# PEER layers: even two-bank split of the 640 token columns in the three-pass matmuls, with the PSUM readers changed to match

A Trainium2 kernel in raw Bass, reviewed for correctness before it was run.

## The reference

~~~python
import math
import jax, jax.numpy as jnp
from jax import lax
import numpy as np
D_MODEL = 1024
BATCH = 1
SEQ = 128
DEPTH = 2
DEC_BATCH = 1
DEC_SEQ = 512
PAST_LEN = 128
GRID_W = 64
N_SSD = (DEPTH + 1) // 2
N_GDN = DEPTH // 2
CHUNK = 64
CONV_K = 3
EPS = 1e-6
SSD_INNER = 2 * D_MODEL
SSD_HEAD_DIM = 64
SSD_HEADS = SSD_INNER // SSD_HEAD_DIM
SSD_GROUPS = 4
SSD_HPG = SSD_HEADS // SSD_GROUPS
SSD_STATE = 128
SSD_GN = SSD_GROUPS * SSD_STATE
SSD_CONV_DIM = SSD_INNER + 2 * SSD_GN
SSD_PROJ = SSD_INNER + SSD_CONV_DIM + 2 * SSD_HEADS
GDN_HEADS = 8
GDN_DK = 128
GDN_DV = 256
GDN_QK = GDN_HEADS * GDN_DK
GDN_VW = GDN_HEADS * GDN_DV
GDN_CONV_DIM = 2 * GDN_QK + GDN_VW
GDN_PROJ = GDN_CONV_DIM + GDN_VW + 4 * GDN_HEADS
PEER_HEADS = 8
N_KEYS = 128
N_EXPERTS = N_KEYS * N_KEYS
PEER_TOPK = 16
PEER_DKEY = 256
PEER_HALF = PEER_DKEY // 2
PEER_BLOCK = 128
kernel_name = "bidir_ssd_deltanet_peer_diffusion_step"
def rmsnorm(x, g):
    xf = x.astype(jnp.float32)
    xf = xf * lax.rsqrt(jnp.mean(xf * xf, axis=-1, keepdims=True) + EPS)
    return (xf * g.astype(jnp.float32)).astype(x.dtype)
def adaln(x, g, shift, scale):
    return rmsnorm(x, g) * (1 + scale) + shift
def l2norm(x):
    return x * lax.rsqrt(jnp.sum(x * x, axis=-1, keepdims=True) + EPS)
def short_conv(x, w):
    pad = CONV_K // 2
    n = x.shape[1]
    xp = jnp.pad(x, ((0, 0), (pad, pad), (0, 0)))
    return sum(xp[:, t:t + n] * w[t] for t in range(CONV_K))
def grid_pos_embed(n, dtype):
    rows = n // GRID_W
    r = jnp.repeat(jnp.arange(rows, dtype=jnp.float32), GRID_W)
    col = jnp.tile(jnp.arange(GRID_W, dtype=jnp.float32), rows)
    quarter = D_MODEL // 4
    omega = 1.0 / (10000.0 ** (jnp.arange(quarter, dtype=jnp.float32) / quarter))
    def enc(p):
        ang = p[:, None] * omega[None, :]
        return jnp.concatenate([jnp.sin(ang), jnp.cos(ang)], axis=-1)
    return jnp.concatenate([enc(r), enc(col)], axis=-1).astype(dtype)
def ssd_scan(x, dt, a, bm, cm, s0):
    b, n, G, R, P = x.shape
    N = bm.shape[-1]
    nc = n // CHUNK
    x = x.reshape(b, nc, CHUNK, G, R, P)
    dt = dt.reshape(b, nc, CHUNK, G, R)
    bm = bm.reshape(b, nc, CHUNK, G, N)
    cm = cm.reshape(b, nc, CHUNK, G, N)
    acs = jnp.cumsum(dt * a, axis=2)
    xdt = x * dt[..., None]
    idx = jnp.arange(CHUNK)
    tril = (idx[:, None] >= idx[None, :])[:, :, None, None]
    lmat = jnp.exp(jnp.where(tril, acs[:, :, :, None] - acs[:, :, None], -jnp.inf))
    cb = jnp.einsum('bcign,bcjgn->bcijg', cm, bm)
    y_in = jnp.einsum('bcijgr,bcjgrp->bcigrp', cb[..., None] * lmat, xdt)
    xw = xdt * jnp.exp(acs[:, :, -1:] - acs)[..., None]
    e_acs = jnp.exp(acs)
    dec = jnp.exp(acs[:, :, -1])
    def step(s, inp):
        xw_c, b_c, c_c, e_c, d_c = inp
        y_c = jnp.einsum('bign,bgrpn->bigrp', c_c, s) * e_c[..., None]
        s = s * d_c[..., None, None] + jnp.einsum('bjgn,bjgrp->bgrpn', b_c, xw_c)
        return s, y_c
    seqs = tuple(jnp.moveaxis(t, 1, 0) for t in (xw, bm, cm, e_acs, dec))
    s_fin, y_x = lax.scan(step, s0, seqs)
    y = y_in + jnp.moveaxis(y_x, 0, 1)
    return y.reshape(b, n, G, R, P), s_fin
def gdn_scan(q, k, v, beta, g, s0):
    b, n, H, DK = q.shape
    DV = v.shape[-1]
    nc = n // CHUNK
    def to_chunks(t):
        t = t.reshape((b, nc, CHUNK) + t.shape[2:])
        return jnp.moveaxis(t, 2, 3)
    q, k, v, beta, g = (to_chunks(t) for t in (q, k, v, beta, g))
    gc = jnp.cumsum(g, axis=-1)
    idx = jnp.arange(CHUNK)
    incl = idx[:, None] >= idx[None, :]
    strict = idx[:, None] > idx[None, :]
    decay = jnp.exp(jnp.where(incl, gc[..., :, None] - gc[..., None, :], -jnp.inf))
    kb = k * beta[..., None]
    vb = v * beta[..., None]
    m = jnp.where(strict, jnp.einsum('bnhid,bnhjd->bnhij', kb, k) * decay, 0.0)
    eye = jnp.eye(CHUNK, dtype=m.dtype)
    tmat = lax.linalg.triangular_solve(m + eye, jnp.broadcast_to(eye, m.shape), left_side=True, lower=True)
    u = tmat @ vb
    w = tmat @ (kb * jnp.exp(gc)[..., None])
    a_qk = jnp.where(incl, jnp.einsum('bnhid,bnhjd->bnhij', q, k) * decay, 0.0)
    qg = q * jnp.exp(gc)[..., None]
    kg = k * jnp.exp(gc[..., -1:] - gc)[..., None]
    glast = jnp.exp(gc[..., -1])
    def step(s, inp):
        u_c, w_c, a_c, qg_c, kg_c, gl_c = inp
        v_new = u_c - w_c @ s
        o_c = qg_c @ s + a_c @ v_new
        s = s * gl_c[..., None, None] + jnp.swapaxes(kg_c, -1, -2) @ v_new
        return s, o_c
    seqs = tuple(jnp.moveaxis(t, 1, 0) for t in (u, w, a_qk, qg, kg, glast))
    s_fin, o = lax.scan(step, s0, seqs)
    o = jnp.moveaxis(jnp.moveaxis(o, 0, 1), 3, 2).reshape(b, n, H, DV)
    return o, s_fin
def ssd_mixer(h, w_in, conv_w, conv_b, dt_bias, a_log, d_skip, norm_g, w_out, s0_f, s0_b):
    f32 = jnp.float32
    b, n, _ = h.shape
    proj = h @ w_in
    z = proj[..., :SSD_INNER]
    xbc = proj[..., SSD_INNER:SSD_INNER + SSD_CONV_DIM]
    dt_raw = proj[..., SSD_INNER + SSD_CONV_DIM:]
    xbc = jax.nn.silu(short_conv(xbc, conv_w) + conv_b).astype(f32)
    xs = xbc[..., :SSD_INNER].reshape(b, n, SSD_GROUPS, SSD_HPG, SSD_HEAD_DIM)
    bm = xbc[..., SSD_INNER:SSD_INNER + SSD_GN].reshape(b, n, SSD_GROUPS, SSD_STATE)
    cm = xbc[..., SSD_INNER + SSD_GN:].reshape(b, n, SSD_GROUPS, SSD_STATE)
    dt = jax.nn.softplus(dt_raw.astype(f32).reshape(b, n, 2, SSD_GROUPS, SSD_HPG)
                         + dt_bias.astype(f32).reshape(2, SSD_GROUPS, SSD_HPG))
    a = -jnp.exp(a_log.astype(f32)).reshape(2, SSD_GROUPS, SSD_HPG)
    st = (b, SSD_GROUPS, SSD_HPG, SSD_HEAD_DIM, SSD_STATE)
    y_f, s_f = ssd_scan(xs, dt[:, :, 0], a[0], bm, cm, s0_f.astype(f32).reshape(st))
    y_b, s_b = ssd_scan(xs[:, ::-1], dt[:, ::-1, 1], a[1], bm[:, ::-1], cm[:, ::-1], s0_b.astype(f32).reshape(st))
    y = y_f + y_b[:, ::-1] + xs * d_skip.astype(f32).reshape(SSD_GROUPS, SSD_HPG, 1)
    y = rmsnorm(y.reshape(b, n, SSD_INNER) * jax.nn.silu(z.astype(f32)), norm_g)
    out = y.astype(h.dtype) @ w_out
    hs = (b, SSD_HEADS, SSD_HEAD_DIM, SSD_STATE)
    return out, s_f.reshape(hs).astype(h.dtype), s_b.reshape(hs).astype(h.dtype)
def gdn_mixer(h, w_in, conv_w, dt_bias, a_log, norm_g, w_out, s0_f, s0_b):
    f32 = jnp.float32
    b, n, _ = h.shape
    proj = h @ w_in
    qkv = jax.nn.silu(short_conv(proj[..., :GDN_CONV_DIM], conv_w)).astype(f32)
    z = proj[..., GDN_CONV_DIM:GDN_CONV_DIM + GDN_VW].astype(f32).reshape(b, n, GDN_HEADS, GDN_DV)
    ab = proj[..., GDN_CONV_DIM + GDN_VW:].astype(f32).reshape(b, n, 2, 2, GDN_HEADS)
    q = l2norm(qkv[..., :GDN_QK].reshape(b, n, GDN_HEADS, GDN_DK)) * (GDN_DK ** -0.5)
    k = l2norm(qkv[..., GDN_QK:2 * GDN_QK].reshape(b, n, GDN_HEADS, GDN_DK))
    v = qkv[..., 2 * GDN_QK:].reshape(b, n, GDN_HEADS, GDN_DV)
    beta = jax.nn.sigmoid(ab[:, :, 0])
    g = -jnp.exp(a_log.astype(f32)) * jax.nn.softplus(ab[:, :, 1] + dt_bias.astype(f32))
    o_f, s_f = gdn_scan(q, k, v, beta[:, :, 0], g[:, :, 0], s0_f.astype(f32))
    o_b, s_b = gdn_scan(q[:, ::-1], k[:, ::-1], v[:, ::-1], beta[:, ::-1, 1], g[:, ::-1, 1], s0_b.astype(f32))
    o = rmsnorm(o_f + o_b[:, ::-1], norm_g) * jax.nn.silu(z)
    out = o.reshape(b, n, GDN_VW).astype(h.dtype) @ w_out
    return out, s_f.astype(h.dtype), s_b.astype(h.dtype)
def peer(h, w_q, keys, u_tab, v_tab):
    b, n, D = h.shape
    xt = h.reshape(-1, PEER_BLOCK, D)
    def block(xb):
        t = xb.shape[0]
        q = (xb @ w_q).reshape(t, PEER_HEADS, 2, PEER_HALF)
        s = jnp.einsum('thsk,shnk->thsn', q, keys).astype(jnp.float32)
        sv, si = lax.top_k(s, PEER_TOPK)
        comb = (sv[:, :, 0, :, None] + sv[:, :, 1, None, :]).reshape(t, PEER_HEADS, PEER_TOPK * PEER_TOPK)
        cv, ci = lax.top_k(comb, PEER_TOPK)
        i1 = jnp.take_along_axis(si[:, :, 0], ci // PEER_TOPK, axis=-1)
        i2 = jnp.take_along_axis(si[:, :, 1], ci % PEER_TOPK, axis=-1)
        eid = (i1 * N_KEYS + i2).reshape(t, PEER_HEADS * PEER_TOPK)
        gate = jax.nn.softmax(cv, axis=-1).reshape(t, PEER_HEADS * PEER_TOPK)
        u = jnp.take(u_tab, eid, axis=0)
        act = jax.nn.gelu(jnp.einsum('td,ted->te', xb, u).astype(jnp.float32), approximate=False) * gate
        vv = jnp.take(v_tab, eid, axis=0)
        return jnp.einsum('te,ted->td', act.astype(xb.dtype), vv)
    return lax.map(block, xt).reshape(b, n, D)
def setup_inputs(seed: int = 0) -> dict:
    key = jax.random.key(seed)
    ks = jax.random.split(key, 32)
    D = D_MODEL
    def nrm(i, shape, s):
        return jax.random.normal(ks[i], shape, jnp.float32) * s
    def uni(i, shape, lo, hi):
        return jax.random.uniform(ks[i], shape, jnp.float32, lo, hi)
    def dt_bias(i, shape):
        dt = jnp.exp(uni(i, shape, math.log(1e-3), math.log(1e-1)))
        return dt + jnp.log(-jnp.expm1(-dt))
    ssd_st = (DEC_BATCH, N_SSD, SSD_HEADS, SSD_HEAD_DIM, SSD_STATE)
    gdn_st = (DEC_BATCH, N_GDN, GDN_HEADS, GDN_DK, GDN_DV)
    return {
        "x_prompt": nrm(0, (BATCH, SEQ, D), 1.0),
        "x_sample": nrm(1, (DEC_BATCH, DEC_SEQ, D), 1.0),
        "c": nrm(2, (DEC_BATCH, D), 1.0),
        "state_ssd_fwd": nrm(3, ssd_st, 0.02),
        "state_ssd_bwd": nrm(4, ssd_st, 0.02),
        "state_gdn_fwd": nrm(5, gdn_st, 0.1),
        "state_gdn_bwd": nrm(6, gdn_st, 0.1),
        "c_ctx": nrm(7, (D,), 1.0),
        "w_mod": nrm(8, (DEPTH, D, 6 * D), 0.5 * D ** -0.5),
        "b_mod": nrm(9, (DEPTH, 6 * D), 0.02),
        "norm_mix_g": 1.0 + nrm(10, (DEPTH, D), 0.02),
        "norm_ffn_g": 1.0 + nrm(11, (DEPTH, D), 0.02),
        "ssd_w_in": nrm(12, (N_SSD, D, SSD_PROJ), D ** -0.5),
        "ssd_conv_w": nrm(13, (N_SSD, CONV_K, SSD_CONV_DIM), CONV_K ** -0.5),
        "ssd_conv_b": nrm(14, (N_SSD, SSD_CONV_DIM), 0.02),
        "ssd_dt_bias": dt_bias(15, (N_SSD, 2, SSD_HEADS)),
        "ssd_a_log": jnp.log(uni(16, (N_SSD, 2, SSD_HEADS), 1.0, 16.0)),
        "ssd_d": 1.0 + nrm(17, (N_SSD, SSD_HEADS), 0.02),
        "ssd_norm_g": 1.0 + nrm(18, (N_SSD, SSD_INNER), 0.02),
        "ssd_w_out": nrm(19, (N_SSD, SSD_INNER, D), SSD_INNER ** -0.5),
        "gdn_w_in": nrm(20, (N_GDN, D, GDN_PROJ), D ** -0.5),
        "gdn_conv_w": nrm(21, (N_GDN, CONV_K, GDN_CONV_DIM), CONV_K ** -0.5),
        "gdn_dt_bias": dt_bias(22, (N_GDN, 2, GDN_HEADS)),
        "gdn_a_log": jnp.log(uni(23, (N_GDN, 2, GDN_HEADS), 1.0, 16.0)),
        "gdn_norm_g": 1.0 + nrm(24, (N_GDN, GDN_DV), 0.02),
        "gdn_w_out": nrm(25, (N_GDN, GDN_VW, D), GDN_VW ** -0.5),
        "peer_w_q": nrm(26, (DEPTH, D, PEER_HEADS * PEER_DKEY), D ** -0.5),
        "peer_keys": nrm(27, (DEPTH, 2, PEER_HEADS, N_KEYS, PEER_HALF), PEER_HALF ** -0.5),
        "peer_u": nrm(28, (DEPTH, N_EXPERTS, D), D ** -0.5),
        "peer_v": nrm(29, (DEPTH, N_EXPERTS, D), 0.5),
        "final_norm_g": 1.0 + nrm(30, (D,), 0.02),
    }
def reference(x_prompt, x_sample, c, state_ssd_fwd, state_ssd_bwd, state_gdn_fwd, state_gdn_bwd, c_ctx,
              w_mod, b_mod, norm_mix_g, norm_ffn_g,
              ssd_w_in, ssd_conv_w, ssd_conv_b, ssd_dt_bias, ssd_a_log, ssd_d, ssd_norm_g, ssd_w_out,
              gdn_w_in, gdn_conv_w, gdn_dt_bias, gdn_a_log, gdn_norm_g, gdn_w_out,
              peer_w_q, peer_keys, peer_u, peer_v, final_norm_g):
    xp = x_prompt
    xs = x_sample + grid_pos_embed(x_sample.shape[1], x_sample.dtype)[None]
    bp = xp.shape[0]
    ssd_f, ssd_b, gdn_f, gdn_b = [], [], [], []
    for i in range(DEPTH):
        mod_p = jnp.split((jax.nn.silu(c_ctx) @ w_mod[i] + b_mod[i])[None, None, :], 6, axis=-1)
        mod_s = jnp.split((jax.nn.silu(c) @ w_mod[i] + b_mod[i])[:, None, :], 6, axis=-1)
        hp = adaln(xp, norm_mix_g[i], mod_p[0], mod_p[1])
        hs = adaln(xs, norm_mix_g[i], mod_s[0], mod_s[1])
        j = i // 2
        if i % 2 == 0:
            prm = (ssd_w_in[j], ssd_conv_w[j], ssd_conv_b[j], ssd_dt_bias[j], ssd_a_log[j], ssd_d[j], ssd_norm_g[j], ssd_w_out[j])
            z0 = jnp.zeros((bp, SSD_HEADS, SSD_HEAD_DIM, SSD_STATE), xp.dtype)
            mp, sf, sb = ssd_mixer(hp, *prm, z0, z0)
            ms, _, _ = ssd_mixer(hs, *prm, state_ssd_fwd[:, j], state_ssd_bwd[:, j])
            ssd_f.append(sf)
            ssd_b.append(sb)
        else:
            prm = (gdn_w_in[j], gdn_conv_w[j], gdn_dt_bias[j], gdn_a_log[j], gdn_norm_g[j], gdn_w_out[j])
            z0 = jnp.zeros((bp, GDN_HEADS, GDN_DK, GDN_DV), xp.dtype)
            mp, sf, sb = gdn_mixer(hp, *prm, z0, z0)
            ms, _, _ = gdn_mixer(hs, *prm, state_gdn_fwd[:, j], state_gdn_bwd[:, j])
            gdn_f.append(sf)
            gdn_b.append(sb)
        xp = xp + mod_p[2] * mp
        xs = xs + mod_s[2] * ms
        hp = adaln(xp, norm_ffn_g[i], mod_p[3], mod_p[4])
        hs = adaln(xs, norm_ffn_g[i], mod_s[3], mod_s[4])
        xp = xp + mod_p[5] * peer(hp, peer_w_q[i], peer_keys[i], peer_u[i], peer_v[i])
        xs = xs + mod_s[5] * peer(hs, peer_w_q[i], peer_keys[i], peer_u[i], peer_v[i])
    y_prompt = rmsnorm(xp, final_norm_g)
    y_sample = rmsnorm(xs, final_norm_g)
    new_state_ssd_fwd = jnp.stack(ssd_f, axis=1)
    new_state_ssd_bwd = jnp.stack(ssd_b, axis=1)
    new_state_gdn_fwd = jnp.stack(gdn_f, axis=1)
    new_state_gdn_bwd = jnp.stack(gdn_b, axis=1)
    return (y_prompt, y_sample, new_state_ssd_fwd, new_state_ssd_bwd, new_state_gdn_fwd, new_state_gdn_bwd)
_drawn_inputs = setup_inputs
def setup_inputs(seed=0):
    import zlib
    import numpy as np
    out = dict(_drawn_inputs(seed))
    spreads = {}
    factors = {'state_ssd_fwd': 8.0,
     'state_ssd_bwd': 7.258,
     'state_gdn_fwd': 4.361,
     'state_gdn_bwd': 3.677,
     'norm_ffn_g': 3.251,
     'ssd_d': 8.0,
     'ssd_norm_g': 3.955,
     'gdn_norm_g': 70.432,
     'final_norm_g': 2.753}
    for name, (base, spread) in spreads.items():
        noise = np.random.default_rng([zlib.crc32(name.encode()), seed]).standard_normal(out[name].shape)
        drawn = base * np.exp(spread * noise) if base else spread * noise
        out[name] = __import__('jax').numpy.asarray(drawn.astype(out[name].dtype))
    for name, factor in factors.items():
        out[name] = (out[name] * factor).astype(out[name].dtype)
    return out
~~~

## The kernel before

This version passed the check below.

Parts that the change does not touch are left out, as marked.

~~~python
from contextlib import ExitStack
import concourse.bass as bass
import numpy as np
from concourse import mybir
ALU = mybir.AluOpType
ACT = mybir.ActivationFunctionType
AX = mybir.AxisListType
F32 = mybir.dt.float32
U32 = mybir.dt.uint32
F16 = mybir.dt.float16
F32R = mybir.dt.float32r
P = 128
D = 1024
KT = D // P
CTX, LAT = 128, 512
T = CTX + LAT
NC = T // P
SEG = ((0, LAT), (LAT, T))
CTXC = NC - 1
DEPTH = 2
EPS = 1e-6
NEG = -1.0e30
SLOT = 1024
NSLOT = 4
SG, SR, SP_, SN = 4, 8, 64, 128
SH = SG * SR
SXT = SR * SP_ // P
SCONV = SXT + 2
STILES = SCONV + SXT
SINNER = SH * SP_
GH, GDK, GDV = 8, 128, 256
GVT = GDV // P
GCONV = 2 + GVT
GTILES = GCONV + GVT
LEVELS = 7
PH, NK, TOPK, PHALF = 8, 128, 16, 128
NE = NK * NK
EB = 2
NB = NK // EB
CONSTS = ("ident", "ones", "tri_f", "tri_b", "neg_f", "neg_b", "sneg_f", "sneg_b", "iota")
def constants():
    r, c = np.arange(P)[:, None], np.arange(P)[None, :]
    out = {
        "ident": r == c,
        "ones": np.ones((P, P)),
        "tri_f": r <= c,
        "tri_b": r >= c,
        "neg_f": np.where(c >= r, 0.0, NEG),
        "neg_b": np.where(c <= r, 0.0, NEG),
        "sneg_f": np.where(c < r, 0.0, NEG),
        "sneg_b": np.where(c > r, 0.0, NEG),
        "iota": c + 0 * r,
    }
    return np.ascontiguousarray(np.stack([out[n] for n in CONSTS], 1).astype(np.float32))
def level_masks():
    r, c = np.arange(P)[:, None], np.arange(P)[None, :]
    low = [(r // s % 2 == 1) & (c // s == r // s - 1) for s in (1 << n for n in range(LEVELS))]
    return np.stack([np.stack(low, 1), np.stack([m.T for m in low], 1)], 1).astype(np.float32)
class Slots:
    def __init__(self, sem, order):
        self.ready = [sem(f"psum{s}_ready") for s in range(NSLOT)]
        self.free = [sem(f"psum{s}_free") for s in range(NSLOT)]
        self.per = [0] * NSLOT
        self.at = {}
        for key, slot in order:
            self.at[key] = (slot, self.per[slot])
            self.per[slot] += 1
    def slot(self, key):
        return self.at[key][0]
    def credit(self, engine):
        for s in range(NSLOT):
            if self.per[s]:
                engine.sem_inc(self.free[s], 1)
    def claim(self, pe, key, i=0):
        s, n = self.at[key]
        pe.wait_ge(self.free[s], i * self.per[s] + n + 1)
    def wait(self, engine, key, i=0):
        s, n = self.at[key]
        engine.wait_ge(self.ready[s], i * self.per[s] + n + 1)
class Core:
    def __init__(self, nc, ctx, dram):
        self.nc, self.dram = nc, dram
        def sb(name, shape, dtype=F32):
            return ctx.enter_context(nc.sbuf_tensor(name, shape, dtype))
        self.x = sb("residual", [P, KT, T])
        self.h = None
        self.const = sb("consts", [P, len(CONSTS), P])
        self.mod = sb("modulation", [P, DEPTH, 6, KT, 2])
        self.gains = sb("norm_gains", [P, 2 * DEPTH + 1, KT, 2])
        self.ps = ctx.enter_context(nc.psum_tensor("psum", [P, NSLOT, SLOT], F32))
    def hidden(self, ctx, name):
        self.h = ctx.enter_context(self.nc.sbuf_tensor(name, [P, KT, T], F32))
    def c(self, name):
        return self.const[:, CONSTS.index(name), :]
    def stage(self, ctx, name):
        nc = self.nc
        sems = []
        def clear():
            nc.clear_and_free_semaphores(sems)
            nc.all_engine_barrier()
        ctx.callback(clear)
        def sb(label, shape, dtype=F32):
            return ctx.enter_context(nc.sbuf_tensor(f"{name}_{label}", shape, dtype))
        def sem(label):
            sems.append(nc.alloc_semaphore(f"{name}_{label}"))
            return sems[-1]
        return sb, sem
def one(ap, i):
    return ap[:, bass.ds(i, 1)]
def both(nc, out, lhsT, rhs, start, stop):
    nc.tensor.matmul(out[:, 0:LAT], lhsT, rhs[:, 0:LAT], start=start, stop=stop)
    return nc.tensor.matmul(out[:, LAT:T], lhsT, rhs[:, LAT:T], start=start, stop=stop)
def bcast(ap, axis, shape):
    return ap.unsqueeze(axis).to_broadcast(shape)
def load_phase(k):
    nc, d = k.nc, k.dram
    with ExitStack() as ctx:
        sb, sem = k.stage(ctx, "load")
        pos = sb("pos", [P, KT, LAT])
        loaded, added = sem("loaded"), sem("added")
        block = ctx.enter_context(nc.Block())
        @block.sync
        def _(sp):
            sp.dma_start(k.x[:], d["x"]).then_inc(loaded, 16)
            sp.dma_start(pos[:], d["pos"]).then_inc(loaded, 16)
            sp.dma_start(k.const[:], d["consts"]).then_inc(loaded, 16)
            sp.dma_start(k.gains[:], d["gains"]).then_inc(loaded, 16)
        @block.vector
        def _(dve):
            dve.wait_ge(loaded, 64)
            nc.vector.tensor_tensor(k.x[:, :, 0:LAT], k.x[:, :, 0:LAT], pos[:], ALU.add).then_inc(added, 1)
            dve.wait_ge(added, 1)
def modulation_phase(k):
    nc, d = k.nc, k.dram
    N = DEPTH * 6 * KT // 4
    TILES = DEPTH * 6 * KT
    with ExitStack() as ctx:
        sb, sem = k.stage(ctx, "mod")
        cond, silu = sb("cond", [P, KT, 2]), sb("silu", [P, KT, 2])
        bias = sb("bias", [P, TILES, 2])
        w = sb("w", [P, 2, KT, 4 * P])
        rows = sb("rows", [2, TILES * P])
        out = k.mod[:].rearrange("p l s k g -> p (l s k) g")
        small, activated = sem("small_loaded"), sem("silu_ready")
        w_loaded = [sem(f"w{b}_loaded") for b in range(2)]
# ... lines 146 to 179 left out
        def _(dve):
# ... lines 181 to 187 left out
            dve.wait_ge(turned, 1)
            nc.vector.tensor_tensor(out, k.ps[:, 2, 0:2 * TILES].rearrange("p (q g) -> p q g", g=2), bias[:], ALU.add)
def norm_phase(k, name, src, tiles, finish, out_dram=None):
    nc = k.nc
    with ExitStack() as ctx:
# ... lines 193 to 209 left out
        def _(pe):
            for t in range(tiles):
                pe.wait_ge(squared, t + 1)
                both(nc, out, k.c("ones"), sq[:, t % 2], t == 0, t == tiles - 1).then_inc(summed, 1)
        @block.vector
        def _(dve):
# ... lines 216 to 223 left out
        def _(sp):
            sp.wait_ge(normed, 1)
            if out_dram is not None:
                sp.dma_start(out_dram, k.h[:]).then_inc(stored, 16)
                sp.wait_ge(stored, 16)
def split(nc, engine, hi, lo, src):
    nc.vector.tensor_copy(hi, src)
    engine.drain()
    nc.vector.tensor_tensor(lo, src, hi.bitcast(F32), ALU.subtract)
def adaln_phase(k, layer, half, parts=None):
    nc = k.nc
    with ExitStack() as ctx:
        gain = ctx.enter_context(nc.sbuf_tensor(f"adaln_gain{layer}{half}", [P, KT, 2], F32))
        def finish(dve, rstd):
            nc.vector.scalar_tensor_tensor(gain[:], k.mod[:, layer, 3 * half + 1], 1.0, k.gains[:, 2 * half + layer],
                                           ALU.add, ALU.mult)
            for t in range(KT):
                nc.vector.tensor_tensor(k.h[:, t], k.x[:, t], rstd[:], ALU.mult)
            dve.drain()
            for t in range(KT):
                for g, (a, b) in enumerate(SEG):
                    nc.vector.tensor_scalar(k.h[:, t, a:b], k.h[:, t, a:b], gain[:, t, g:g + 1],
                                            k.mod[:, layer, 3 * half, t, g:g + 1], ALU.mult, ALU.add)
            if parts is not None:
                dve.drain()
                split(nc, dve, parts[0][:], parts[1][:], k.h[:])
        norm_phase(k, f"adaln{layer}{half}", k.x, KT, finish)
def final_phase(k):
    nc = k.nc
# ... lines 253 to 257 left out
def softplus_steps(nc, engine, which, v, e, u, l, done):
# ... lines 259 to 265 left out
    engine.wait_ge(done, 1)
    nc.vector.tensor_scalar(u, e, 1.0, None, ALU.add).then_inc(done, 1)
    engine.wait_ge(done, 3)
    nc.vector.tensor_scalar(u, u, 1.0, None, ALU.subtract)
# ... lines 270 to 282 left out
def conv_taps(nc, out, src, w0, w2):
# ... lines 284 to 289 left out
    return last
def out_projection_phase(k, name, w_dram, src, tiles, layer):
    nc = k.nc
    with ExitStack() as ctx:
# ... lines 294 to 328 left out
SDT, SDTA, SACS, SW, SDEC = range(5)
def ssd_steps_phase(k, stats):
    nc, d = k.nc, k.dram
    H2 = 2 * SH
    with ExitStack() as ctx:
# ... lines 334 to 372 left out
        def _(dve):
            dve.wait_ge(loaded, 48)
            dve.wait_ge(made, 1)
            nc.vector.tensor_tensor(stats[:, SDT], k.ps[:, 0, 0:NC * H2].rearrange("p (c h) -> p c h", h=H2),
                                    bcast(bias[:], 1, [P, NC, H2]), ALU.add).then_inc(raw, 1)
            softplus_steps(nc, dve, "dve", dt, e[:], u[:], l[:], steps)
            dve.wait_ge(neg_a, 1)
# ... lines 380 to 387 left out
def ssd_groups_phase(k, stats, y):
    nc, d = k.nc, k.dram
    NW = 2
    assert STILES % NW == 0
    FWD, BWD = 0, 1
# ... lines 393 to 398 left out
    with ExitStack() as ctx:
# ... lines 400 to 418 left out
        B, C = xbc[:, SXT], xbc[:, SXT + 1]
# ... lines 420 to 519 left out
        def _(act):
            act.wait_ge(small, 32)
            with act.Fori(0, SG) as i:
# ... lines 523 to 540 left out
                for c in range(NC):
                    slots.wait(act, ("turn", c), i)
                    s = slots.slot(("turn", c))
                    nc.scalar.copy(tok[:, c], ps[:, s, 0:(SXT + 1) * P]).then_inc(slots.free[s], 1)
                    act.drain()
                    act.sem_inc(turned, 1)
# ... lines 547 to 556 left out
        def _(dve):
# ... lines 558 to 560 left out
            with dve.Fori(0, SG) as i:
# ... lines 562 to 587 left out
                for n, (dr, c) in enumerate(incs):
# ... lines 589 to 606 left out
                    nc.vector.tensor_tensor(state[:, dr, c + 1 if dr == FWD else c - 1], ps[:, s, 0:SXT * P],
                                            decayed[:], ALU.add).then_inc(slots.free[s], 1)
                    dve.drain()
                dve.sem_inc(states_ready, 1)
# ... lines 611 to 620 left out
                def heads_out(q):
                    slots.wait(dve, ("y", q), i)
                    s = slots.slot(("y", q))
                    nc.vector.scalar_tensor_tensor(ysum[:], xbc[:, q], skip[:, q:q + 1], ps[:, s, 0:T],
                                                   ALU.mult, ALU.add).then_inc(slots.free[s], 1)
                    dve.drain()
                    nc.vector.tensor_tensor(y[:, bass.ds(SXT * i + q, 1)].rearrange("p o t -> p (o t)"),
# ... lines 628 to 656 left out
def ssd_mixer(k):
    nc = k.nc
    with ExitStack() as ctx:
        y = ctx.enter_context(nc.sbuf_tensor("ssd_y", [P, SINNER // P, T], F32))
        with ExitStack() as inner:
            stats = inner.enter_context(nc.sbuf_tensor("ssd_stats_all", [P, 5, NC, 2 * SH], F32))
            ssd_steps_phase(k, stats)
            ssd_groups_phase(k, stats, y)
        gain = ctx.enter_context(nc.sbuf_tensor("ssd_gain", [P, SINNER // P], F32))
# ... lines 666 to 678 left out
GB, GG, GC, GNBE, GKW, GDEC = range(6)
# ... lines 680 to 741 left out
def gdn_heads_phase(k, stats, y, gain):
    nc, d = k.nc, k.dram
    NW = 2
    FWD, BWD = 0, 1
    NEGS = (("sneg_f", "neg_f", "tri_f"), ("sneg_b", "neg_b", "tri_b"))
# ... lines 747 to 764 left out
    with ExitStack() as ctx:
# ... lines 766 to 806 left out
        NS = len(steps) // 2
# ... lines 808 to 831 left out
        def _(pe):
            pe.sem_inc(w_free, NW)
            with pe.Fori(0, GH) as i:
# ... lines 835 to 870 left out
                NX = LEVELS - 1
# ... lines 872 to 938 left out
        def _(act):
            act.wait_ge(small, 32)
            with act.Fori(0, GH) as i:
# ... lines 942 to 968 left out
                for c in range(NC):
                    slots.wait(act, ("turn", c), i)
                    s = slots.slot(("turn", c))
                    nc.scalar.copy(tok[:, c], ps[:, s, 0:(1 + GVT) * P]).then_inc(slots.free[s], 1)
                act.drain()
                act.sem_inc(turned, 1)
# ... lines 975 to 982 left out
                for n in range(1, LEVELS):
                    for dr in range(2):
                        slots.wait(act, ("lx", n, dr), i)
                        s = slots.slot(("lx", n, dr))
                        nc.scalar.copy(lx[:, dr], ps[:, s, 0:T]).then_inc(slots.free[s], 1)
                        act.drain()
                        act.sem_inc(lx_ready[dr], 1)
# ... lines 990 to 999 left out
        def _(dve):
# ... lines 1001 to 1005 left out
            with dve.Fori(0, GH) as i:
                def result(key):
                    slots.wait(dve, key, i)
                    return ps[:, slots.slot(key)], slots.free[slots.slot(key)]
                dve.wait_ge(head_free, i + 1)
                nc.vector.tensor_copy(st[:].rearrange("p k c (d o) -> p (k c d) o", o=1),
# ... lines 1012 to 1033 left out
                for dr in range(2):
                    src, _ = result(("g", dr))
                    for c in range(NC):
# ... lines 1037 to 1039 left out
                        nc.vector.scalar_tensor_tensor(aqk[:, dr, cs(c)], src[:, cs(c)], gc, k.c(NEGS[dr][1]),
                                                       ALU.subtract, ALU.add)
                    dve.drain()
                    dve.sem_inc(diff, 1)
# ... lines 1044 to 1084 left out
                for m in range(NS):
# ... lines 1086 to 1090 left out
                    for dr, c in pair:
                        if c != CTXC:
                            src, free = result(("ks", dr, c))
                            nc.vector.scalar_tensor_tensor(rhs[:, dr], src[:, 0:GDV], st[:, GNBE, c, dr:dr + 1],
                                                           rhs[:, dr], ALU.mult, ALU.add).then_inc(free, 1)
                            dve.drain()
                        dve.sem_inc(rhs_ready[dr], 1)
# ... lines 1098 to 1102 left out
                    for dr, c in pair:
# ... lines 1104 to 1108 left out
                        else:
                            nc.vector.scalar_tensor_tensor(state[:, dr, c + 1 if dr == FWD else c - 1],
                                                           state[:, dr, c], st[:, GDEC, c, dr:dr + 1],
                                                           src[:, 0:GDV], ALU.mult, ALU.add).then_inc(free, 1)
                        dve.drain()
                        dve.sem_inc(state_ready[dr], 1)
                dve.wait_ge(oroot, i + 1)
                dve.wait_ge(gated, i + 1)
                nc.vector.reciprocal(root[:, 0], root[:, 0])
                dve.drain()
                for v in range(GVT):
                    src, free = result(("o", v))
                    nc.vector.scalar_tensor_tensor(root[:, 1], root[:, 0], gain[:, v:v + 1], src[:, 0:T],
                                                   ALU.mult, ALU.mult).then_inc(free, 1)
                    dve.drain()
                    nc.vector.tensor_tensor(y[:, bass.ds(GVT * i + v, 1)].rearrange("p o t -> p (o t)"),
                                            root[:, 1], z[:, v], ALU.mult)
                    dve.drain()
                dve.sem_inc(head_free, 1)
def gdn_mixer(k):
    nc = k.nc
    with ExitStack() as ctx:
        y = ctx.enter_context(nc.sbuf_tensor("gdn_y", [P, GH * GVT, T], F32))
        stats = ctx.enter_context(nc.sbuf_tensor("gdn_stats_all", [P, 6, NC, 2 * GH], F32))
        gain = ctx.enter_context(nc.sbuf_tensor("gdn_gain", [P, GVT], F32))
        with ExitStack() as inner:
            _, sem = k.stage(inner, "gdn_gain")
            got = sem("loaded")
            block = inner.enter_context(nc.Block())
            @block.sync
            def _(sp):
                sp.dma_start(gain[:], k.dram["gdn_norm"]).then_inc(got, 16)
                sp.wait_ge(got, 16)
        gdn_steps_phase(k, stats)
        gdn_heads_phase(k, stats, y, gain)
        out_projection_phase(k, "gdn_out", k.dram["gdn_w_out"], y, GH * GVT, 1)
def three_passes(nc, out, w, x, start, stop):
    both(nc, out, w[0], x[0], start, False)
    both(nc, out, w[0], x[1], False, False)
    return both(nc, out, w[1], x[0], False, stop)
HALF = P // 2
NHALF = T // HALF
TG = 8
def top16(nc, dve, values, spare, best, index):
    for c in range(NC):
        nc.vector.max(best[:, c, 0:8], values[:, c])
    dve.drain()
    for c in range(NC):
        nc.vector.match_replace(spare[:, c], best[:, c, 0:8], values[:, c], 4 * NEG)
        nc.vector.max_index(index[:, c, 0:8], best[:, c, 0:8], values[:, c])
    dve.drain()
    for c in range(NC):
        nc.vector.max(best[:, c, 8:16], spare[:, c])
    dve.drain()
    for c in range(NC):
        nc.vector.max_index(index[:, c, 8:16], best[:, c, 8:16], spare[:, c])
    dve.drain()
def peer_retrieval_phase(k, layer, parts, picks):
    nc, d = k.nc, k.dram
    order = [(("proj", s), s) for s in range(2)] + [(("score", s), 2 + s) for s in range(2)]
    K2 = TOPK * TOPK
    with ExitStack() as ctx:
        sb, sem = k.stage(ctx, f"top{layer}")
        slots = Slots(sem, order)
        w, keys = sb("w", [P, 2, KT, P]), sb("keys", [P, 2, NK])
        whi, wlo = sb("w_hi", [P, 2, KT, P], F32R), sb("w_lo", [P, 2, KT, P], F32R)
        hi_ready, w_split = [sem(f"w{s}_hi_ready") for s in range(2)], [sem(f"w{s}_split") for s in range(2)]
        q = sb("q", [P, 2, T])
        score, spare = sb("score", [P, 2, NC, NK]), sb("spare", [P, NC, K2])
        best, index = sb("best", [P, 2, NC, TOPK]), sb("index", [P, 2, NC, TOPK], U32)
# ... lines 1179 to 1191 left out
        def _(sp):
            with sp.Fori(0, PH) as i:
                for s in range(2):
                    sp.wait_ge(w_free, 2 * i + s + 1)
                    sp.dma_start(w[:, s], d[f"peer_w_q{layer}"][bass.ds(2 * i + s, 1)]
                                 .rearrange("o p k n -> p (o k) n")).then_inc(w_loaded[s], 16)
                    sp.dma_start(keys[:, s], d[f"peer_keys{layer}"][bass.ds(2 * i + s, 1)]
                                 .rearrange("o p n -> p (o n)")).then_inc(k_loaded[s], 16)
        @block.tensor
        def _(pe):
            pe.sem_inc(w_free, 2)
            with pe.Fori(0, PH) as i:
                for s in range(2):
                    pe.wait_ge(w_split[s], i + 1)
                    slots.claim(pe, ("proj", s), i)
                    for kt in range(KT):
                        last = three_passes(nc, ps[:, s], (whi[:, s, kt], wlo[:, s, kt]),
                                            (parts[0][:, kt], parts[1][:, kt]), kt == 0, kt == KT - 1)
                    last.then_inc(slots.ready[s], 1)
                for s in range(2):
                    pe.wait_ge(k_loaded[s], 16 * (i + 1))
                    pe.wait_ge(q_ready, 2 * i + s + 1)
                    slots.claim(pe, ("score", s), i)
                    for c in range(NC):
                        last = nc.tensor.matmul(ps[:, 2 + s, c * NK:(c + 1) * NK], q[:, s, c * P:(c + 1) * P],
                                                keys[:, s], start=True, stop=True)
                    last.then_inc(slots.ready[2 + s], 1)
                    slots.wait(pe, ("score", s), i)
                    pe.sem_inc(w_free, 1)
        @block.scalar
        def _(act):
            act.sem_inc(slots.free[0], 1)
            act.sem_inc(slots.free[1], 1)
            act.sem_inc(slots.free[2], 1)
            act.sem_inc(slots.free[3], 1)
            act.sem_inc(score_seen, 2)
            def scores(i):
                for s in range(2):
                    act.wait_ge(w_loaded[s], 16 * (i + 1))
                    act.wait_ge(score_seen, 2 * i + s + 1)
                    nc.scalar.copy(whi[:, s], w[:, s])
                    act.drain()
                    act.sem_inc(hi_ready[s], 1)
                for s in range(2):
                    slots.wait(act, ("proj", s), i)
                    nc.scalar.copy(q[:, s], ps[:, s, 0:T]).then_inc(slots.free[s], 1)
                    act.drain()
                    act.sem_inc(q_ready, 1)
                for s in range(2):
                    slots.wait(act, ("score", s), i)
                    act.wait_ge(score_free, 2 * i + s + 1)
                    nc.scalar.copy(score[:, s].rearrange("p c n -> p (c n)"), ps[:, 2 + s, 0:T]
                                   ).then_inc(slots.free[2 + s], 1)
                    act.drain()
                    act.sem_inc(score_ready, 1)
                    act.sem_inc(score_seen, 1)
            def power(i):
                act.wait_ge(centred, i + 1)
                nc.scalar.activation(out[:, 2], out[:, 2], ACT.Exp).then_inc(powered, 1)
            scores(0)
            with act.Fori(0, PH - 1) as i:
                scores(i + 1)
                power(i)
            power(PH - 1)
        @block.gpsimd
        def _(pool):
            with pool.Fori(0, PH) as i:
                for s in range(2):
                    pool.wait_ge(hi_ready[s], i + 1)
                    nc.gpsimd.tensor_tensor(wlo[:, s].rearrange("p k n -> p (k n)"),
                                            w[:, s].rearrange("p k n -> p (k n)"),
                                            whi[:, s].rearrange("p k n -> p (k n)").bitcast(F32), ALU.subtract
                                            ).then_inc(w_split[s], 1)
        @block.vector
        def _(dve):
            dve.sem_inc(score_free, 2)
            with dve.Fori(0, PH) as i:
# ... lines 1269 to 1274 left out
                nc.vector.tensor_tensor(c4, bcast(best[:, 0], 3, [P, NC, TOPK, TOPK]),
                                        bcast(best[:, 1], 2, [P, NC, TOPK, TOPK]), ALU.add)
                nc.vector.tensor_copy(indexf[:], index[:])
                dve.drain()
# ... lines 1279 to 1286 left out
                for s in range(2):
# ... lines 1288 to 1293 left out
                    dve.drain()
                    nc.vector.tensor_reduce(out[:, s].rearrange("p c r -> p (c r)"), hit[:], AX.X, ALU.add)
                    dve.drain()
                dve.wait_ge(powered, i + 1)
                nc.vector.tensor_reduce(total[:], out[:, 2], AX.X, ALU.add)
                dve.drain()
                nc.vector.reciprocal(total[:], total[:])
# ... lines 1301 to 1306 left out
def peer_gates_phase(k, layer, picks, gates):
    nc = k.nc
    SCALE = float(2 ** 15)
    G = 2 * TG
    with ExitStack() as ctx:
        sb, sem = k.stage(ctx, f"gate{layer}")
        turned = sb("turned", [P, 3, T])
        scaled = sb("scaled", [P, T])
# ... lines 1315 to 1324 left out
        PER = HALF // (2 * G)
# ... lines 1326 to 1338 left out
        def _(pe):
# ... lines 1340 to 1346 left out
            with pe.Fori(0, NC) as c:
                for b in range(2):
                    with pe.Fori(0, PER) as g:
                        n = (2 * c + b) * PER + g
                        for j in range(2):
                            pe.wait_ge(hot_ready[j], n + 1)
                            for q in range(2):
                                pe.wait_ge(ps_free[j], 2 * n + q + 1)
                                for u in range(q * TG, (q + 1) * TG):
                                    o = ps[:, 2 * j + q, (u % TG) * NK:(u % TG + 1) * NK]
                                    nc.tensor.matmul(o, second[:, j, :, u], high[:, j, :, u], start=True, stop=False)
                                    last = nc.tensor.matmul(o, second[:, j, :, u], low[:, j, :, u],
                                                            start=False, stop=True)
                                last.then_inc(used[j], 1)
        @block.scalar
# ... lines 1362 to 1411 left out
def peer_experts_phase(k, layer, parts, gates):
    nc, d = k.nc, k.dram
    u_dram, v_dram = d[f"peer_u{layer}"], d[f"peer_v{layer}"]
    g_dram = gates.rearrange("n p (b e) t -> b p n e t", e=EB)
    assert EB == 2
    with ExitStack() as ctx:
        sb, sem = k.stage(ctx, f"dense{layer}")
        u, v = sb("u", [P, 2, EB * D]), sb("v", [P, 2, EB * D])
        uhi, ulo, vhi, vlo = (sb(n, [P, 2, EB * D], F32R) for n in ("u_hi", "u_lo", "v_hi", "v_lo"))
        g = sb("g", [P, 2, NHALF, EB, HALF])
        act_out = sb("gelu", [P, EB, T])
        ahi, alo = sb("a_hi", [P, 2, EB, T], F32R), sb("a_lo", [P, 2, EB, T], F32R)
        u_loaded, v_loaded, g_loaded = ([sem(f"{n}{b}_loaded") for b in range(2)] for n in "uvg")
        s_ready, s_free = [sem(f"s{e}_ready") for e in range(2)], [sem(f"s{e}_free") for e in range(2)]
        o_ready, o_free = [sem(f"o{j}_ready") for j in range(2)], [sem(f"o{j}_free") for j in range(2)]
        uhi_ready, vhi_ready, ahi_ready = sem("u_hi_ready"), sem("v_hi_ready"), sem("a_hi_ready")
# ... lines 1428 to 1430 left out
        OP = KT // 2
# ... lines 1432 to 1448 left out
        def _(pe):
# ... lines 1450 to 1452 left out
            def score(n, b):
                pe.wait_ge(u_split, n + 3)
                for e in range(EB):
                    pe.wait_ge(s_free[e], n + 1)
                    for kt in range(KT):
                        cut = slice((e * KT + kt) * P, (e * KT + kt + 1) * P)
                        last = three_passes(nc, ps[:, e], (uhi[:, b, cut], ulo[:, b, cut]),
                                            (parts[0][:, kt], parts[1][:, kt]), kt == 0, kt == KT - 1)
                    last.then_inc(s_ready[e], 1)
            def output(n, b):
                pe.wait_ge(v_split, n + 3)
                pe.wait_ge(a_split, EB * (n + 2))
                for t in range(KT):
                    pe.wait_ge(o_free[t % 2], OP * n + t // 2 + 1)
                    for e in range(EB):
                        cut = slice(e * D + t * P, e * D + (t + 1) * P)
                        last = three_passes(nc, ps[:, 2 + t % 2], (vhi[:, b, cut], vlo[:, b, cut]),
                                            (ahi[:, b, e], alo[:, b, e]), e == 0, e == EB - 1)
                    last.then_inc(o_ready[t % 2], 1)
            score(0, 0)
            with pe.Fori(0, NB // 2 - 1) as i:
                score(2 * i + 1, 1)
                output(2 * i, 0)
                score(2 * i + 2, 0)
                output(2 * i + 1, 1)
            score(NB - 1, 1)
            output(NB - 2, 0)
            output(NB - 1, 1)
        @block.scalar
        def _(act):
            for e in range(2):
                act.sem_inc(s_free[e], 1)
            def high_u(n, b, i):
                act.wait_ge(u_loaded[b], 16 * (i + 1))
                act.wait_ge(s_ready[1], n + 1)
                nc.scalar.copy(uhi[:, b], u[:, b]).then_inc(uhi_ready, 1)
            def high_v(n, b, i):
                act.wait_ge(v_loaded[b], 16 * (i + 1))
                act.wait_ge(o_ready[1], OP * (n + 1))
                nc.scalar.copy(vhi[:, b], v[:, b]).then_inc(vhi_ready, 1)
            def activate(n, b):
                for e in range(EB):
                    act.wait_ge(s_ready[e], n + 3)
                    act.wait_ge(a_split, EB * n + e + 1)
                    nc.scalar.activation(act_out[:, e], ps[:, e, 0:T], ACT.Gelu).then_inc(s_free[e], 1)
                    act.drain()
                    act.sem_inc(activated, 1)
                    act.wait_ge(gated, EB * (n + 2) + e + 1)
                    nc.scalar.copy(ahi[:, b, e], act_out[:, e]).then_inc(ahi_ready, 1)
            high_u(0, 0, 0)
            high_u(1, 1, 0)
            high_v(0, 0, 0)
            activate(0, 0)
            with act.Fori(0, NB // 2 - 1) as i:
                high_u(2 * i + 2, 0, i + 1)
                high_v(2 * i + 1, 1, i)
                activate(2 * i + 1, 1)
                high_u(2 * i + 3, 1, i + 1)
                high_v(2 * i + 2, 0, i + 1)
                activate(2 * i + 2, 0)
            high_v(NB - 1, 1, NB // 2 - 1)
            activate(NB - 1, 1)
        @block.vector
        def _(dve):
            dve.sem_inc(gated, 2 * EB)
            dve.sem_inc(a_split, EB)
            dve.sem_inc(u_split, 2)
            dve.sem_inc(v_split, 2)
            for j in range(2):
                dve.sem_inc(o_free[j], 1)
            def low_u(n, b):
                dve.wait_ge(uhi_ready, n + 1)
                nc.vector.tensor_tensor(ulo[:, b], u[:, b], uhi[:, b].bitcast(F32), ALU.subtract).then_inc(u_split, 1)
            def low_v(n, b):
                dve.wait_ge(vhi_ready, n + 1)
                nc.vector.tensor_tensor(vlo[:, b], v[:, b], vhi[:, b].bitcast(F32), ALU.subtract).then_inc(v_split, 1)
            def gate(n, b, i, e):
                if e == 0:
                    dve.wait_ge(g_loaded[b], 16 * (i + 1))
                dve.wait_ge(activated, EB * n + e + 1)
                ae = act_out[:, e].rearrange("p (n t) -> p n t", t=HALF)
                nc.vector.tensor_tensor(ae, ae, g[:, b, :, e], ALU.mult).then_inc(gated, 1)
            def low_a(n, b, e):
                dve.wait_ge(ahi_ready, EB * n + e + 1)
                nc.vector.tensor_tensor(alo[:, b, e], act_out[:, e], ahi[:, b, e].bitcast(F32), ALU.subtract
                                        ).then_inc(a_split, 1)
            def add(n, t):
                dve.wait_ge(o_ready[t % 2], OP * (n + 2) + t // 2 + 1)
                for s, (lo, hi) in enumerate(SEG):
                    x = k.x[:, t, lo:hi]
                    last = nc.vector.scalar_tensor_tensor(x, ps[:, 2 + t % 2, lo:hi], k.mod[:, layer, 5, t, s:s + 1],
                                                          x, ALU.mult, ALU.add)
                last.then_inc(o_free[t % 2], 1)
            def stage(n, b, i, ni, more):
                if more:
                    low_u(n + 2, b)
                low_v(n + 1, 1 - b)
                gate(n + 1, 1 - b, ni, 0)
                low_a(n + 1, 1 - b, 0)
                for t in range(KT):
                    if t == 2:
                        gate(n + 1, 1 - b, ni, 1)
                    if t == 4:
                        low_a(n + 1, 1 - b, 1)
                    add(n, t)
            low_u(0, 0)
            low_u(1, 1)
            low_v(0, 0)
            for e in range(EB):
                gate(0, 0, 0, e)
                low_a(0, 0, e)
            with dve.Fori(0, NB // 2 - 1) as i:
                stage(2 * i, 0, i, i, True)
                stage(2 * i + 1, 1, i, i + 1, True)
            stage(NB - 2, 0, 0, NB // 2 - 1, False)
            for t in range(KT):
                add(NB - 1, t)
def peer_mixer(k, layer):
    nc = k.nc
    gates = nc.dram_tensor(f"gate_matrix{layer}", (NHALF, P, NK, HALF), F32, kind="Internal").ap()
    with ExitStack() as ctx:
        parts = [ctx.enter_context(nc.sbuf_tensor(f"peer_in{layer}_{n}", [P, KT, T], F32R)) for n in ("hi", "lo")]
        with ExitStack() as inner:
            k.hidden(inner, f"peer_in{layer}")
            adaln_phase(k, layer, 1, parts)
        with ExitStack() as inner:
            picks = inner.enter_context(nc.sbuf_tensor(f"picks{layer}", [P, NC, 3, P], F32))
            peer_retrieval_phase(k, layer, parts, picks)
            peer_gates_phase(k, layer, picks, gates)
        peer_experts_phase(k, layer, parts, gates)
def build(nc, dram):
    with ExitStack() as ctx:
        k = Core(nc, ctx, dram)
        load_phase(k)
        modulation_phase(k)
        for layer, mixer in enumerate((ssd_mixer, gdn_mixer)):
            with ExitStack() as scope:
                k.hidden(scope, f"mixer_in{layer}")
                adaln_phase(k, layer, 0)
                mixer(k)
            peer_mixer(k, layer)
        k.hidden(ctx, "normed_out")
        final_phase(k)
def grid_positions():
    width, quarter = 64, D // 4
    omega = (1.0 / (np.float32(10000.0) ** (np.arange(quarter, dtype=np.float32) / quarter))).astype(np.float32)
    def enc(p):
        ang = p.astype(np.float32)[:, None] * omega[None, :]
        return np.concatenate([np.sin(ang), np.cos(ang)], -1)
    t = np.arange(LAT)
    return np.concatenate([enc(t // width), enc(t % width)], -1).astype(np.float32)
def features_first(a):
    n, f = a.shape
    return np.ascontiguousarray(a.reshape(n, f // P, P).transpose(2, 1, 0))
def weight_tiles(w, columns=None):
    if columns is not None:
        w = w[:, columns]
    kk, n = w.shape
    return np.ascontiguousarray(w.reshape(kk // P, P, n // P, P).transpose(2, 1, 0, 3))
def lay_out(a):
    a = {n: np.asarray(v) for n, v in a.items()}
# ... lines 1614 to 1661 left out
    for l in range(DEPTH):
# ... lines 1663 to 1665 left out
        out[f"peer_v{l}"] = a["peer_v"][l].reshape(NB, EB, P, D).transpose(0, 2, 1, 3)
    return {n: np.ascontiguousarray(v) for n, v in out.items()}
def kernel(**inputs):
    import concourse.bacc as bacc
    from concourse.bass_utils import run_bass_kernel_spmd
    nc = bacc.Bacc("TRN2", target_bir_lowering=False, num_devices=1)
    arrays = lay_out(inputs)
    dram = {n: nc.dram_tensor(f"in_{n}", v.shape, mybir.dt.from_np(v.dtype), kind="ExternalInput").ap()
            for n, v in arrays.items()}
    outputs = {"y": (P, KT, T), "ssd_out": (2 * SG, SN, SXT * P), "gdn_out": (2 * GH, GDK, GDV)}
    for n, shape in outputs.items():
        dram[n] = nc.dram_tensor(f"out_{n}", shape, F32, kind="ExternalOutput").ap()
# ... lines 1678 to 1681 left out
    gdn = got["out_gdn_out"].reshape(GH, 2, GDK, GDV).transpose(1, 0, 2, 3).reshape(2, 1, 1, GH, GDK, GDV)
    return (np.ascontiguousarray(y[None, LAT:]), np.ascontiguousarray(y[None, :LAT]),
            np.ascontiguousarray(ssd[0]), np.ascontiguousarray(ssd[1]),
            np.ascontiguousarray(gdn[0]), np.ascontiguousarray(gdn[1]))
~~~

## The change

The three-pass float32r matmuls of the PEER query projection, expert scores and expert output covered 640 tokens as 512 plus 128 columns. The change splits them as 320 plus 320, one half at the start of each of a slot's two PSUM banks, so that no matmul is narrow. `banked` gives the slot's view with the gap and `halves` the matching view of a dense row. The residual add walks `PIECES`, which cuts at both the bank boundary and the latent/context boundary.

~~~diff
--- before.py
+++ after.py
@@ -19,8 +19,10 @@
 CTXC = NC - 1
 DEPTH = 2
 EPS = 1e-6
 NEG = -1.0e30
+BANKED = T // 2
+PIECES = ((0, 0, BANKED, 0), (0, BANKED, LAT, 512), (1, LAT, T, 512 + LAT - BANKED))
 SLOT = 1024
 NSLOT = 4
 SG, SR, SP_, SN = 4, 8, 64, 128
 SH = SG * SR
@@ -109,8 +111,19 @@
     return ap[:, bass.ds(i, 1)]
 def both(nc, out, lhsT, rhs, start, stop):
     nc.tensor.matmul(out[:, 0:LAT], lhsT, rhs[:, 0:LAT], start=start, stop=stop)
     return nc.tensor.matmul(out[:, LAT:T], lhsT, rhs[:, LAT:T], start=start, stop=stop)
+def banked(slot):
+    return slot.rearrange("p (b t) -> p b t", b=2)[:, :, 0:BANKED]
+def three_passes(nc, slot, w, x, start, stop):
+    out = banked(slot)
+    for n, (lhsT, rhs) in enumerate(((w[0], x[0]), (w[0], x[1]), (w[1], x[0]))):
+        for b in range(2):
+            last = nc.tensor.matmul(out[:, b], lhsT, rhs[:, b * BANKED:(b + 1) * BANKED],
+                                    start=start and n == 0, stop=stop and n == 2)
+    return last
+def halves(ap):
+    return ap.rearrange("p (b t) -> p b t", b=2)
 def bcast(ap, axis, shape):
     return ap.unsqueeze(axis).to_broadcast(shape)
 def load_phase(k):
     nc, d = k.nc, k.dram
@@ -1141,12 +1154,8 @@
                 sp.wait_ge(got, 16)
         gdn_steps_phase(k, stats)
         gdn_heads_phase(k, stats, y, gain)
         out_projection_phase(k, "gdn_out", k.dram["gdn_w_out"], y, GH * GVT, 1)
-def three_passes(nc, out, w, x, start, stop):
-    both(nc, out, w[0], x[0], start, False)
-    both(nc, out, w[0], x[1], False, False)
-    return both(nc, out, w[1], x[0], False, stop)
 HALF = P // 2
 NHALF = T // HALF
 TG = 8
 def top16(nc, dve, values, spare, best, index):
@@ -1233,9 +1242,9 @@
                     act.drain()
                     act.sem_inc(hi_ready[s], 1)
                 for s in range(2):
                     slots.wait(act, ("proj", s), i)
-                    nc.scalar.copy(q[:, s], ps[:, s, 0:T]).then_inc(slots.free[s], 1)
+                    nc.scalar.copy(halves(q[:, s]), banked(ps[:, s])).then_inc(slots.free[s], 1)
                     act.drain()
                     act.sem_inc(q_ready, 1)
                 for s in range(2):
                     slots.wait(act, ("score", s), i)
@@ -1493,9 +1502,9 @@
             def activate(n, b):
                 for e in range(EB):
                     act.wait_ge(s_ready[e], n + 3)
                     act.wait_ge(a_split, EB * n + e + 1)
-                    nc.scalar.activation(act_out[:, e], ps[:, e, 0:T], ACT.Gelu).then_inc(s_free[e], 1)
+                    nc.scalar.activation(halves(act_out[:, e]), banked(ps[:, e]), ACT.Gelu).then_inc(s_free[e], 1)
                     act.drain()
                     act.sem_inc(activated, 1)
                     act.wait_ge(gated, EB * (n + 2) + e + 1)
                     nc.scalar.copy(ahi[:, b, e], act_out[:, e]).then_inc(ahi_ready, 1)
@@ -1537,12 +1546,12 @@
                 nc.vector.tensor_tensor(alo[:, b, e], act_out[:, e], ahi[:, b, e].bitcast(F32), ALU.subtract
                                         ).then_inc(a_split, 1)
             def add(n, t):
                 dve.wait_ge(o_ready[t % 2], OP * (n + 2) + t // 2 + 1)
-                for s, (lo, hi) in enumerate(SEG):
+                for s, lo, hi, at in PIECES:
                     x = k.x[:, t, lo:hi]
-                    last = nc.vector.scalar_tensor_tensor(x, ps[:, 2 + t % 2, lo:hi], k.mod[:, layer, 5, t, s:s + 1],
-                                                          x, ALU.mult, ALU.add)
+                    last = nc.vector.scalar_tensor_tensor(x, ps[:, 2 + t % 2, at:at + hi - lo],
+                                                          k.mod[:, layer, 5, t, s:s + 1], x, ALU.mult, ALU.add)
                 last.then_inc(o_free[t % 2], 1)
             def stage(n, b, i, ni, more):
                 if more:
                     low_u(n + 2, b)
~~~

## The check

The check is the build for the chip, then a run in the instruction-level simulator with its race detector on. The run must end, and the outputs must be finite and agree with the reference within bounds. The ways it can end:

A. it passes
B. a data race: two accesses to the same memory (SBUF, PSUM or DRAM) that nothing orders, a PSUM bank conflict among them
C. a semaphore race: a wait that different increments can meet, or an increment or clear that is not ordered with a wait and can change what the wait sees
D. deadlock or hang: instructions wait on each other for ever, whether the build finds the cycle, the simulator stops, or the run times out
E. NaN or inf turns up in an output or on the way
F. wrong values: finite, but they differ from the reference by more than the check allows
G. a read of memory that was never written or still holds another tile's data, or an access out of bounds
H. the build refuses the kernel: no space, an operand or instruction that the hardware rules do not allow, or a check of the builder such as low-precision accumulation
I. the chip stops the program with an error

## The review, before the run

**Layout of a slot.** `SLOT` is 1024 fp32, which is two banks of 512. `banked` views it as `[P, 2, 512]` and keeps `0:BANKED`, with `BANKED` = 320. Tokens 0–319 sit at columns 0–319, and tokens 320–639 at columns 512–831. Each matmul writes 320 columns inside one bank, so the PSUM page's one-bank limit holds. The rhs slices `b * BANKED:(b + 1) * BANKED` are 0:320 and 320:640, which cover T exactly.

**Accumulation flags.** For each bank the first matmul is n == 0 at the caller's first step, with `start=start and n == 0`. The last is n == 2 with `stop=stop and n == 2`. Each bank gets one start and one stop per group. The two open groups lie in different banks, so one start cannot clear the other's written-bits. Operand pairs keep their order hi·hi, hi·lo, lo·hi, so each column sums the same products in the same order as before.

**Callers and readers of `three_passes`.** The visible callers pass whole slots: `ps[:, s]`, `ps[:, e]`, `ps[:, 2 + t % 2]`. The rearrange with b=2 therefore sees 1024 columns each time. Each of the three has one reader:
- The query copy reads `banked(ps[:, s])` into `halves(q[:, s])`. Both are `[P, 2, 320]`, and q stays dense in token order for the score matmuls, which slice `c * P`.
- Gelu reads `banked(ps[:, e])` into `halves(act_out[:, e])`. The gate's later view with t=HALF still sees dense tokens.
- `add` reads through `PIECES`, worked out below.

The score copy `ps[:, 2 + s, 0:T]` is left dense. This is correct, because its producer writes `c * NK:(c + 1) * NK` and does not use `three_passes`.

**`PIECES`, the place that deserves the least trust.**
- (0, 0, 320, 0) reads columns 0–319.
- (0, 320, 512, 512) reads columns 512–703. Token 320 is at 512, as written.
- (1, 512, 640, 704) reads columns 704–831. Token 512 belongs at 512 + 192 = 704.

The slice `at:at + hi - lo` gives widths 320, 192 and 128, equal to the x slices. The modulation index is 0 for latent tokens and 1 for context, as in `SEG`. No column in the gaps 320–511 or 832–1023 is read, so stale or unwritten PSUM is never touched.

**Ordering.** No semaphore count changes.
- PE returns its final matmul (bank 1, third pass), and the caller attaches `slots.ready`, `s_ready` or `o_ready` to it. The matmul writing bank 0 is earlier in the same in-order stream.
- In `add`, three vector instructions replace two, and only the last carries `then_inc(o_free[t % 2], 1)`. The old version also relied on the last one covering an earlier one. `OP * n + t // 2 + 1` still counts one release per t.
- The three x pieces are disjoint. The next `add` to the same t comes after an `o_ready` that depends on this `o_free`.
- ScalarE still evacuates both banks in one instruction before releasing the slot. PE does not return to the slot until then, so no bank conflict arises.

**Build rules.** Copy and activation on 3-D views are already in use (`whi[:, s]`, `out[:, 2]`). The old evacuation also crossed the two banks. Offset 320 is 1280 bytes, well aligned for float32r, and 320 is even. `T` and `LAT` are defined above `BANKED`. `scalar_tensor_tensor` still takes a single PSUM tensor input.

**Numerics.** Values per column should be unchanged, so the top-16 choice should not move.

**What remains.** An unshown caller might pass a slice instead of a slot, or an unshown local name might hide `halves` or `banked`. The old helper was defined just before the PEER code and every visible use is there, so both look unlikely.

Chances: A 95%, B 1%, C 0.5%, D 0.5%, E 0.3%, F 1.2%, G 0.5%, H 0.9%, I 0.1%.

Forecast: A

## The result

The version passed the check.

## Which parts matter

Each of these was run through the same check:

- the change without its part at lines 1237 to 1237 (from `nc.scalar.copy(q[:, s], ps[:, s, 0:T]).then_inc(slots.free[s], 1)`) of the kernel before: gave wrong values ("output 0 (1, 128, 1024): relative error 5.125e-01 (under 2e-2 is asked for); farthest at (0, 94, 27): 31.782054901123047 for 15.534749031066895 / output 1 (1, 512, 1024): relative error 3.811e-01 (under 2e-2 is asked for); farthest at (0, 501, 293): 16.017234802246094 for -10.764657020568848 / output 2 (1, 1, 32, 64, 128): relative error 6.494e-06 (under 2e-2 is asked for); farthest at (0, 0, 9, 1, 59): 1.113341212272644 for 1.1133548021316528")
- the change without its part at lines 1497 to 1497 (from `nc.scalar.activation(act_out[:, e], ps[:, e, 0:T], ACT.Gelu).then_inc(`) of the kernel before: gave wrong values ("output 0 (1, 128, 1024): relative error 4.340e-01 (under 2e-2 is asked for); farthest at (0, 8, 27): -8.6926908493042 for 5.960959434509277 / output 1 (1, 512, 1024): relative error 5.909e-01 (under 2e-2 is asked for); farthest at (0, 347, 753): 14.437040328979492 for -16.787250518798828 / output 2 (1, 1, 32, 64, 128): relative error 6.494e-06 (under 2e-2 is asked for); farthest at (0, 0, 9, 1, 59): 1.113341212272644 for 1.1133548021316528")

## Why

The change moves where a token lives in PSUM. It holds because the writer and all three of its readers moved together.

**Writer.** `three_passes` writes through `banked(slot)`. Tokens 0–319 go to columns 0–319 and tokens 320–639 to columns 512–831. Each matmul stays inside one 512-column bank. In each bank only n == 0 at the caller's first step carries `start`, and the two open groups are in different banks, so neither clears the other's written-bits. Placing the second half at column 320 instead would send one matmul across the bank boundary at 512 (not run).

**Query copy.** `nc.scalar.copy(halves(q[:, s]), banked(ps[:, s]))` reads the same layout and makes `q` dense again for the score matmuls. The run without this part shows the need. The old `ps[:, s, 0:T]` gets tokens 0–319 right and takes columns 320–511, which this writer no longer fills, for tokens 320–511. It then gives tokens 512–639 (the context) columns 512–639, which hold latent tokens 320–447. The run gave relative errors of 5.125e-01 on output 0 and 3.811e-01 on output 1.

**Gelu.** `nc.scalar.activation(halves(act_out[:, e]), banked(ps[:, e]), ACT.Gelu)` has the same role for the expert scores. Without it the run gave 4.340e-01 and 5.909e-01.

In both runs output 2 stayed at 6.494e-06. That is an SSD state, produced in layer 0 before any PEER code runs, so the damage starts after that state, as this explanation requires. The farthest latent tokens, 501 and 347, both lie in 320–511. That fits, but it is weak evidence, since the layer-1 GDN mixer can spread an early error to other tokens.

Both runs ended in finite wrong values, with no report of an unwritten read. `ps` is one tensor held for the whole kernel, and helpers such as `both` write `out[:, 0:LAT]`, so the gap can hold finite values from earlier work. Which writer left them is not shown.

**Residual add.** `PIECES` must cut at token 320, where the bank changes, and at token 512, where the modulation index changes. The starts are 0, 512 and 512 + 512 − 320 = 704, with widths 320, 192 and 128. Starting the third piece at 512 would add latent tokens 320–447 to the context. Keeping `SEG` would read the gap as well. Neither was run, so for this place the evidence is the arithmetic and the passing whole.

**Score copy.** `ps[:, 2 + s, 0:T]` stays dense correctly. Its writer fills `c * NK:(c + 1) * NK` and does not call `three_passes`.

**Ordering.** The waits and their counts are unchanged. `last` is the bank-1 matmul of the third pass, issued after all bank-0 matmuls of its group, and each caller attaches its ready increment to it. In `add` the increment of `o_free` sits on the third of three vector instructions, where it formerly sat on the second of two. The run with the race detector on passed.

The evidence does not settle whether the even split is faster. The runs do not test the writer or `PIECES` separately.

## On a chip

The pass says nothing of speed, so whether two 320-column matmuls beat 512 plus 128 on a chip is open; no timing is shown. The TensorE page of the Trainium skill gives an isolated warm gap of about N/2.4 + 2.5 ns, which for equal total columns predicts no difference, but it does not time float32r.

## The review in hindsight

The forecast was right. The deciding step was to pair the writer's columns with every reader: "Each of the three has one reader". It then worked out `PIECES` as 0, 512 and 704, and explained why the score copy stays dense. The two runs with a reader's change left out confirm that this pairing carries the result at two of the three readers.

One argument was thin. For the build rules the review cited "Copy and activation on 3-D views are already in use (`whi[:, s]`, `out[:, 2]`)". `whi[:, s]` is a dense SBUF view with no gap, so it is a poor precedent for a PSUM source that skips 192 columns between its halves. A better ground is that `banked` keeps the partitions in dim 0 and puts an ordinary element step of 512 in the next dim. The pass confirms the form.

The review also gave `PIECES` the least trust without saying what a stale dense reader would return. The gap in the long-lived `ps` tensor can hold finite old values, so a missed reader can show as wrong numbers and need not show as an unwritten read.

## What to carry to other kernels

When a change moves data inside a buffer, list every writer and reader of that buffer, and compare the column each reader takes for a given token with the column its writer used. A reader left on the old layout can give finite wrong values with no other error, as both runs with a part left out did. Check too that readers fed by another writer were rightly left alone. Where a piece must respect two boundaries, cut at both and compute each start with numbers.
